# A change to a kernel

A Trainium2 kernel in raw Bass. Each change is traced through the code before it is run; then its result is given, and at the end why.

## The inputs

From the reference program:

~~~python
D_MODEL = 1024
BATCH = 1
SEQ = 256
DEPTH = 1
HEAD_DIM = 64
A_HEADS = 8
B_HEADS = 8
IDX_HEADS = 8
IDX_DIM = 64
DILATED_PATTERNS = ((128, 1), (512, 4), (2048, 16))
TOPK_MAX = 256
D_A = A_HEADS * HEAD_DIM
D_B = B_HEADS * HEAD_DIM
D_FF = ((8 * D_MODEL + 767) // 768) * 256
ROPE_THETA = 10000.0
RMS_EPS = 1e-6
BLOCK = 128
ATTN_SCALE = HEAD_DIM ** -0.5
IDX_SCALE = (IDX_DIM ** -0.5) * (IDX_HEADS ** -0.5)
IN_SPLITS = (D_A, D_A, D_A, D_B, HEAD_DIM, HEAD_DIM, IDX_HEADS * IDX_DIM, IDX_DIM, IDX_HEADS, D_MODEL, D_MODEL)
IN_OFFSETS = tuple(int(o) for o in np.cumsum(IN_SPLITS)[:-1])
D_IN = int(sum(IN_SPLITS))
MIX_WIDTH = D_MODEL
N_HEADS = (MIX_WIDTH // 2) // HEAD_DIM
N_KV_HEADS = 2
ATTN_WIDTH = N_HEADS * HEAD_DIM
KV_WIDTH = N_KV_HEADS * HEAD_DIM
CONV_CH = MIX_WIDTH - ATTN_WIDTH
CONV_GROUPS = CONV_CH // HEAD_DIM
CONV_W = 31
IN_WIDTH = ATTN_WIDTH + 2 * KV_WIDTH + 2 * CONV_CH
Q_BLOCK = 128
GRID_W = 64
ROPE_AXIS_DIM = HEAD_DIM // 2
def setup_inputs(seed=0):
    out = dict(first_inputs(seed))
    for name, value in second_inputs(seed + 1).items():
        if name != "x":
            out[name + "_2"] = value
    return out
def setup_inputs(seed=0):
    import zlib
    import numpy as np
    out = dict(_drawn_inputs(seed))
    spreads = {}
    factors = {'norm1_g_2': 3.384,
     'q_norm_g_2': 8.0,
     'k_norm_g_2': 8.0,
     'conv_b_2': 15.24,
     'conv_ln_g_2': 13.416,
     'conv_ln_b_2': 24.819,
     'norm2_g_2': 10.3,
     'final_g_2': 8.218}
    for name, (base, spread) in spreads.items():
        noise = np.random.default_rng([zlib.crc32(name.encode()), seed]).standard_normal(out[name].shape)
        drawn = base * np.exp(spread * noise) if base else spread * noise
        out[name] = __import__('jax').numpy.asarray(drawn.astype(out[name].dtype))
    for name, factor in factors.items():
        out[name] = (out[name] * factor).astype(out[name].dtype)
    return out
~~~

## The kernel

This version passes the check below. Parts that the changes do not touch are left out, as marked.

~~~python
from contextlib import ExitStack
import numpy as np
import concourse.bass as bass
from concourse import mybir
F32 = mybir.dt.float32
F32R = mybir.dt.float32r
U32 = mybir.dt.uint32
ALU = mybir.AluOpType
ACT = mybir.ActivationFunctionType
AX_X = mybir.AxisListType.X
P = 128
T = 256
TT = T // P
D = 1024
KD = D // P
HD = 64
NH = 8
FF = 2816
KF = FF // P
TOPK = 64
TAPS = 31
PAD = (TAPS - 1) // 2
POOL_TAPS = 17
PE_TAPS = 28
FIRST_TAPS = (1, 3)
TAP_BANK = (2, 0)
NKEY = 128
# ... lines 28 to 31 left out
ETOP = 16
NGATE = 2 * KD
CC = 4
EPS = 1e-6
NNORM = 6
TURNED = (0, 1, 3, 4)
SCALE = HD ** -0.5
# ... lines 39 to 43 left out
RING = 3
# ... lines 45 to 58 left out
    i, first = int(i), n - int(i)
# ... lines 60 to 72 left out
BRIDGE = {0: (0, 4, 4), 1: (8, 0, 5), 2: (18, 9, 2), 3: (8, 7, 5), "up": 5, "mean": 10, "branch": 8}
SMALL = 3 * HD + NH
C_ID, C_COS, C_SIN, C_ACOS, C_ASIN = 0, 128, 256, 384, 512
C_MEAN, C_IOTA, C_LOGC, C_CAUSAL = 640, 768, 784, 784 + 512
NCONST = 784 + 1024
G_NORM, G_QK, G_TAP, G_CONV, G_KEYS = 0, 32, 160, 160 + CC * TAPS, 160 + CC * TAPS + 3 * CC
NPARAM = G_KEYS + 2 * NKEY
# ... lines 80 to 82 left out
    half = HD // 2
# ... lines 84 to 91 left out
        row, col = (pos // 64).astype(np.float32)[:, None] * afreq, (pos % 64).astype(np.float32)[:, None] * afreq
# ... lines 93 to 108 left out
class Psum:
    POOLS = {"D": (0, 1, 2), "S": (3, 4), "T": (5, 6)}
    def __init__(self, banks, filled, emptied):
        self.banks, self.filled, self.emptied = banks, filled, emptied
        self.at, self.order, self.uses, self.turn = {}, [], [0] * 8, dict.fromkeys(self.POOLS, 0)
        self.started = 0
    def plan(self, pool, name, bank=None):
        if bank is None:
            bank = self.POOLS[pool][self.turn[pool] % len(self.POOLS[pool])]
            self.turn[pool] += 1
        self.at[name] = (bank, self.uses[bank])
        self.order.append(name)
        self.uses[bank] += 1
    def bank(self, name):
        return self.banks[self.at[name][0]]
    def start(self, pe, name, freed=None):
        assert self.order[self.started] == name, (self.order[self.started], name)
        self.started += 1
        b, n = self.at[name]
        if freed:
            pe.wait_ge(*freed)
        elif n:
            pe.wait_ge(self.emptied[b], n)
        return self.banks[b]
    def fill(self, ins, name):
        ins.then_inc(self.filled[self.at[name][0]], 1)
    def full(self, eng, name):
        b, n = self.at[name]
        eng.wait_ge(self.filled[b], n + 1)
        return self.banks[b]
    def empty(self, ins, name):
        ins.then_inc(self.emptied[self.at[name][0]], 1)
    def copied(self, eng, name):
        b, n = self.at[name]
        eng.wait_ge(self.emptied[b], n + 1)
# ... lines 144 to 154 left out
def halves_in_order(name):
    halves = [(t, half) for t in range(TT) for half in range(2)]
    return halves if name in (None, "down") else sorted(halves, key=lambda x: x[1])
def nkeys(kind, t):
    return TT if kind == "G" else t + 1
# ... lines 160 to 169 stand in the diff
                ps.plan("S", ("scores",) + units(kind)[s])
            if gate_beside(kind, s) is not None:
                ps.plan("D", ("gate", gate_beside(kind, s)))
# ... lines 173 to 203 left out
    attention("B")
    for c in range(KD):
# ... lines 206 to 213 stand in the diff
    for t in range(TT):
# ... lines 215 to 221 stand in the diff
        ps.plan(None, ("kv2", t), bank=3 + t)
    for t in range(TT):
        ps.plan(None, ("q2", t), bank=t)
# ... lines 225 to 243 left out
        for half in range(2):
            ps.plan(None, ("mix", t, half), bank=(0, 1, 2, 5)[t * 2 + half])
def kernel_body(nc, x_in, stream, consts_in, params_in, norm_final, norm2_g, final_g,
                           peer_u, peer_v, out):
    with ExitStack() as ctx:
        def sb(name, shape, dt=F32):
            return ctx.enter_context(nc.sbuf_tensor(name, shape, dt))
        def sem(name):
            return ctx.enter_context(nc.semaphore(name))
        slab = sb("slab", [P, SLAB])
        base = slab_base(nc, slab)
        def at(name, col, shape, dt=F32):
            assert col + int(np.prod(shape[1:])) <= SLAB, name
            return nc.alloc_sbuf_tensor_at(name, shape, dt, offset=base + 4 * col)
# ... lines 258 to 263 left out
        qT = {n: at(f"qT_{n}", q0 + i * D, [P, 4, T]) for i, n in enumerate(("qi", "qb", "qa", "ka"))}
        qT["q2"] = qT["qi"]
        kT = at("kT", q0 + 4 * D, [P, 2, T])
# ... lines 267 to 272 stand in the diff
        conv_in = at("conv_in", m0, [P, CC, T + 2 * PAD])
        conv_a = at("conv_a", m0 + 1144, [P, CC, T])
        conv_b = at("conv_b", m0 + 1144 + D, [P, CC, T])
# ... lines 276 to 289 left out
        X = at("residual", x0, [P, TT, D])
# ... lines 291 to 296 left out
        hn = at("hn", x0 + 8 * D, [P, TT, D])
        w0 = x0 + 10 * D
        S_sb = at("S_sb", w0, [P, 2, 512])
# ... lines 300 to 302 left out
        relu = at("relu", w0 + 3 * D, [P, 2, 512])
# ... lines 304 to 312 left out
        full = at("full", w0 + 5 * D + 512, [P, 4, 512])
        consts = sb("consts", [P, NCONST])
        params = sb("params", [P, NPARAM])
        gain2 = sb("gain2", [P, D])
# ... lines 317 to 319 left out
        sumsq = sb("sumsq", [P, 2, 2 * NNORM])
        var = sb("var", [P, 2 * NNORM])
        root = sb("root", [P, 2 * NNORM])
        rstd = sb("rstd", [P, 2 * NNORM])
        little = sb("little", [P, 24])
# ... lines 325 to 331 left out
        head_var = sb("head_var", [P, 2, NH])
        head_root = sb("head_root", [P, 2, NH])
# ... lines 334 to 346 left out
        gelu = sb("gelu", [P, ETOP])
# ... lines 348 to 353 stand in the diff
        def table(at, t, n=HD):
# ... lines 355 to 357 left out
        banks = []
        for b in range(6):
            banks.append(ctx.enter_context(nc.psum_tensor(f"bank{b}", [P, 512], F32)))
# ... lines 361 to 366 stand in the diff
        x_in_done = [sem(f"x_in{t}") for t in range(TT)]
# ... lines 368 to 377 left out
        normed = sem("normed")
# ... lines 379 to 389 left out
        ht_full = sem("ht_full")
# ... lines 391 to 397 left out
        head_sq_done = sem("head_sq_done")
        head_var_done = sem("head_var_done")
        head_root_done = sem("head_root_done")
# ... lines 401 to 406 stand in the diff
        lnorm_done = sem("lnorm_done")
        pool_step = sem("pool_step")
        tap_diag_done = sem("tap_diag_done")
        gained = sem("gained")
# ... lines 411 to 446 left out
        def _(sp):
# ... lines 448 to 470 left out
            for t in range(TT):
                for half in range(2):
                    cols = slice(half * 512, (half + 1) * 512)
                    sp.wait_ge(fout_done, 2 * t + half + 1)
                    sp.dma_start(out[t * P:(t + 1) * P, cols], X[:, t, cols]).then_inc(out_done, 16)
            sp.wait_ge(out_done, 2 * 16 * TT)
        @block.tensor
        def _(pe):
# ... lines 479 to 484 left out
            def high_part(name):
                pe.wait_ge(high_done, GRANULES.index(name) + 1)
            def low_part(name):
                n = GRANULES.index(name)
                if n < NGRAN - LATE:
                    pe.wait_ge(split_done, n + 1)
                else:
                    pe.wait_ge(late_split_done, n - (NGRAN - LATE) + 1)
# ... lines 493 to 505 left out
            yT = (yT_hi, yT_lo)
# ... lines 507 to 510 left out
            def normed_turn(i):
                begin, between, end = BRIDGE[i]
                keep_warm(begin)
                for half in range(2):
# ... lines 515 to 521 stand in the diff
                            k = 4 * half + c
# ... lines 523 to 528 stand in the diff
                def wait(half):
                    for t in range(TT):
# ... lines 531 to 555 stand in the diff
                        for t in range(TT):
# ... lines 557 to 566 stand in the diff
                n = GRANULES.index(gname)
                ws = [[w[n % RING][:, 0:KD * width].rearrange("p (k n) -> p k n", k=KD)[:, k] for k in range(KD)] for w in (w_hi, w_lo)]
                done = by_parts(gname, ws, source, range(KD), [bank[:, 0:width] for bank in opened], True, True)
# ... lines 570 to 584 left out
            def turn(source, name, n):
# ... lines 586 to 686 left out
            for c in range(KD):
                w = granule(f"up{c // 2}", KD)
                bank = ps.start(pe, ("up", c))
                for i in range(2):
                    part = [x[:, 4 * i:4 * i + 4, :] for x in w]
                    ins = channels(bank, i, part, (c % 2) * P, yT, range(4 * i, 4 * i + 4), 4 * i)
                ps.fill(ins, ("up", c))
# ... lines 694 to 712 stand in the diff
                                      cut(w, everything, i, slice(half * 512, (half + 1) * 512)), k == 0, k == KF - 1)
                        if j == KF // 2 - 1:
# ... lines 715 to 723 stand in the diff
                pair(f"conv{c}", ("conv", c))
            pe.wait_ge(rotated_done, 12)
            turn(lambda c: rotated[:, 0, c % 2, (c // 2) * P:(c // 2 + 1) * P], ("turn", "k2"), 4)
# ... lines 727 to 733 left out
            for c in range(CC):
                if c % 2 == 0:
# ... lines 736 to 749 stand in the diff
                ps.start(pe, ("out2", t, 0))
            half_sum(0)
            bank = ps.start(pe, ("var",))
# ... lines 753 to 808 left out
            for half in range(2):
                cols = slice(half * 512, (half + 1) * 512)
# ... lines 811 to 816 left out
        def _(act):
            activation = nc.scalar.activation
            steps = [0]
            def settle(ins):
                steps[0] += 1
                ins.then_inc(act_step, 1)
                act.wait_ge(act_step, steps[0])
# ... lines 824 to 827 left out
            def column(buf, n):
                return buf[:, n:n + 1]
            def square(source, t, half, n):
                settle(activation(full[:, 2 * t + half, :], source, ACT.Square, accum_out=sumsq[:, half, n:n + 1]))
            def first_part(n):
                settle(activation(column(var, n), sumsq[:, 0, n:n + 1], ACT.Copy, scale=1.0 / D, bias=EPS))
# ... lines 834 to 846 stand in the diff
                        ps.copied(act, (name, t, half))
                    n = TT * i + t
                    square(X[:, t, half * 512:(half + 1) * 512], t, half, n)
                    if half == 0:
                        first_part(n)
                        continue
                    root_of_sums(n)
                if i == 0:
# ... lines 855 to 879 stand in the diff
                    n = prepared[0]
# ... lines 881 to 885 left out
            def high_of_norm(i, halves=range(2)):
                for half in halves:
                    for t in range(TT):
                        piece = 2 * half + t
                        act.wait_ge(ht_full, 4 * i + piece + 1)
                        activation(hT_hi[:, 4 * half:4 * half + 4, t * P:(t + 1) * P],
                                   ps.bank(("norm", i, t, half))[:, :].rearrange("p (c t) -> p c t", c=4), ACT.Copy).then_inc(ht_high, 1)
# ... lines 893 to 904 left out
            def attention(kind, index, base):
                todo = units(kind)
                for s in range(len(todo) + 1):
                    if s < len(todo):
                        _, t, j = todo[s]
# ... lines 910 to 937 left out
            def sigmoid_of_gates(half):
# ... lines 939 to 941 left out
                activation(part, part, ACT.Sigmoid).then_inc(gate_done, 1)
# ... lines 943 to 971 left out
            for c in range(KD):
                act.wait_ge(merged_sum, c + 1)
                activation(merged_hi[:, c, :], ps.bank(("up", c))[:, 0:T], ACT.Copy).then_inc(merged_high, 1)
# ... lines 975 to 990 stand in the diff
                prepare(f"ffu{j}")
                if j:
                    high_of_ff(j - 1)
# ... lines 994 to 1003 stand in the diff
            for n in range(2 * TT):
                t = n % TT
                name, cols = (("kv2", t), 2 * HD) if n < TT else (("q2", t), NH * HD)
                prepare("kv" if n < TT else "q21")
# ... lines 1008 to 1017 stand in the diff
            prepare("conv3", RING)
            name = ("turn", "k2")
# ... lines 1020 to 1023 left out
            for half in range(2):
                act.wait_ge(center_done, half + 1)
                pair = slice(2 * half, 2 * half + 2)
                activation(conv_b[:, pair, :], conv_a[:, pair, :], ACT.Square).then_inc(square_done, 1)
            warm(ACT.Sqrt)
            act.wait_ge(lvar_done, 1)
            activation(rstd_c[:, 1, :], rstd_c[:, 0, :], ACT.Sqrt).then_inc(lroot_done, 1)
            warm(ACT.Silu)
            for half in range(2):
                act.wait_ge(lnorm_done, half + 1)
                for c in range(2 * half, 2 * half + 2):
                    ins = activation(conv_b[:, c, :], conv_a[:, c, :], ACT.Silu,
                                     bias=params[:, G_CONV + 2 * CC + c:G_CONV + 2 * CC + c + 1],
                                     scale=params[:, G_CONV + CC + c:G_CONV + CC + c + 1])
                settle(ins)
                activation(yT_hi[:, 4 + 2 * half:6 + 2 * half, :], conv_b[:, 2 * half:2 * half + 2, :], ACT.Copy).then_inc(conv_high, 1)
            act.dma_start(gain2[:, :], norm2_g).then_inc(gain2_done, 16)
# ... lines 1041 to 1098 left out
        def _(dve):
# ... lines 1100 to 1103 left out
            def settle(ins):
                steps[0] += 1
                ins.then_inc(dve_step, 1)
                if in_loop[0]:
                    dve.wait_ge(dve_step, loop_step)
                    dve.reg_add(loop_step, loop_step, 1)
                else:
                    dve.wait_ge(dve_step, steps[0])
            def column(buf, n):
                return buf[:, n:n + 1]
            def row(ap, n, width):
                return ap.unsqueeze(1).broadcast_to([P, n, width])
            def each(ap, n, width):
                return ap.unsqueeze(2).broadcast_to([P, n, width])
            def norm_scale(n, done):
                dve.wait_ge(root_done, done)
                settle(v.reciprocal(column(rstd, n), column(root, n)))
            def scaled_tokens(t, source, n):
                for half in range(2):
                    cols = slice(half * 512, (half + 1) * 512)
                    v.tensor_scalar(xs[:, t, cols], source[:, t, cols], column(rstd, n), None, ALU.mult).then_inc(normed, 1)
            def norm(i):
                for t in range(TT):
                    n = TT * TURNED[i] + t
                    norm_scale(n, n + 1)
                    scaled_tokens(t, X, n)
                if i == 0:
                    dve.wait_ge(consts_done, 16)
                turned_norm(i)
            def turned_norm(i):
                for half in range(2):
                    for t in range(TT):
                        bank = ps.full(dve, ("norm", i, t, half))
                        at = G_NORM + 8 * i + 4 * half
                        turned = bank[:, :].rearrange("p (c t) -> p c t", c=4)
                        v.tensor_tensor(turned, turned, each(params[:, at:at + 4], 4, P), ALU.mult).then_inc(ht_full, 1)
                    for t in range(TT):
                        low_of_norm(i, half, t)
            def low_of_norm(i, half, t):
                name = ("norm", i, t, half)
                where = (slice(None), slice(4 * half, 4 * half + 4), slice(t * P, (t + 1) * P))
# ... lines 1145 to 1152 stand in the diff
                    if then:
                        ps.copied(dve, (name, t, half))
                        then(t, slice(half * 512, (half + 1) * 512))
# ... lines 1156 to 1176 left out
            v.memset(little[:, 9:10], 1.0).then_inc(one_done, 1)
# ... lines 1178 to 1310 left out
            def normalise(kind, index, t):
# ... lines 1312 to 1317 left out
                v.tensor_tensor(y_tok[:, :].rearrange("p (h n) -> p h n", h=NH), y_bank[:, :].rearrange("p (h n) -> p h n", h=NH),
                                each(rden[:, index, t, :], NH, HD), ALU.mult).then_inc(y_emptied, 1)
# ... lines 1320 to 1325 left out
            for c in range(KD):
# ... lines 1327 to 1332 left out
                v.tensor_tensor(bank[:, 0:T], bank[:, 0:T], other, ALU.add).then_inc(merged_sum, 1)
# ... lines 1334 to 1346 stand in the diff
                part = full[:, j % 4, :]
                ps.empty(v.tensor_tensor(part, part, bank[:, :], ALU.mult), ("ffu", j))
                ps.copied(dve, ("ffu", j))
# ... lines 1350 to 1366 stand in the diff
                ins = v.tensor_scalar(X[:, t, :], hn[:, t, :], column(rstd, TT * 2 + t), None, ALU.mult)
            settle(ins)
            def head_norm(n, bank, heads):
                b = n % 2
                dve.wait_ge(head_sq_done, n + 1)
                settle(v.tensor_reduce(head_ss[:, b, 0:heads], relu[:, b, 0:heads * HD].rearrange("p (h w) -> p h w", w=HD), AX_X, ALU.add))
                v.tensor_scalar(head_var[:, b, 0:heads], head_ss[:, b, 0:heads], 1.0 / HD, EPS, ALU.mult, ALU.add).then_inc(head_var_done, 1)
                dve.wait_ge(head_root_done, n + 1)
# ... lines 1375 to 1379 left out
            def axial(t, heads, w, a, b):
# ... lines 1381 to 1385 left out
                    sine = turn_tab[:, t, 2 * w + 1, :].rearrange("p (g s w) -> p g s w", g=2, s=2)[:, g]
                    ins = v.tensor_tensor(five(b), five(z)[:, :, ::-1, :], sine.unsqueeze(1).broadcast_to([P, heads, 2, HD // 4]), ALU.mult)
# ... lines 1388 to 1398 stand in the diff
            conv_taps(8)
# ... lines 1400 to 1406 stand in the diff
                a, b = tmp[:, 1, 0:P], tmp[:, 1, P:2 * P]
                axial(t, 2, 1, a, b)
                pair = lambda ap: ap.rearrange("p (h w) -> p h w", h=2).unsqueeze(2).broadcast_to([P, 2, 2, HD])
                v.tensor_tensor(rotated[:, 0, t, 0:2 * P].rearrange("p (h s w) -> p h s w", h=2, s=2), pair(a), pair(b),
                                ALU.add).then_inc(rotated_done, 1)
# ... lines 1412 to 1414 left out
            for t in range(TT):
# ... lines 1416 to 1420 left out
                v.tensor_tensor(rotated[:, 1, t, :], rotated[:, 1, t, :], tmp[:, 1, :], ALU.add).then_inc(rotated_done, 1)
# ... lines 1422 to 1427 stand in the diff
            bank = ps.full(dve, ("mean",))
# ... lines 1429 to 1438 left out
            ps.empty(v.tensor_scalar(rstd_c[:, 0, :], bank[:, 0:T], EPS, None, ALU.add), ("var",))
# ... lines 1440 to 1443 left out
            for half in range(2):
                pair = conv_a[:, 2 * half:2 * half + 2, :]
                v.tensor_tensor(pair, pair, row(rstd_c[:, 0, :], 2, T), ALU.mult).then_inc(lnorm_done, 1)
# ... lines 1447 to 1589 left out
        def _(pool):
            def low_part(n, r):
                pool.wait_ge(high_done, n + 1)
                step = GRAIN // POOL_CUTS
                for i in range(POOL_CUTS):
                    cols = slice(i * step, (i + 1) * step)
                    ins = nc.gpsimd.tensor_tensor(w_lo[r][:, cols], raw[r][:, cols], w_hi[r][:, cols].bitcast(F32), ALU.subtract)
                ins.then_inc(split_done, 1)
# ... lines 1598 to 1607 left out
            done = 0
            for tap in range(TAPS - POOL_TAPS, TAPS):
                first = tap == TAPS - POOL_TAPS
                if not first:
                    pool.wait_ge(pool_step, done)
# ... lines 1613 to 1615 left out
                if not first:
                    pool.wait_ge(pool_step, done)
                    nc.gpsimd.tensor_tensor(conv_p[:, :], conv_p[:, :], conv_m[:, :], ALU.add).then_inc(pool_step, 1)
                    done += 1
# ... lines 1620 to 1626 stand in the diff
            u_count = pool.alloc_register("u_count")
            v_count = pool.alloc_register("v_count")
            def gather(table_in, rows, arrived, b, m, last=None):
                for i in range(2):
                    nc.gpsimd.indirect_dma_start(
                        rows[2 * m + i][:, :], None, table_in,
                        bass.IndirectOffsetOnAxis(ap=expert[:, b, 2 * m + i:2 * m + i + 1], axis=0)).then_inc(arrived[m] if i == 0 or last is None else last, 16)
# ... lines 1634 to 1681 left out
def kernel(**inputs):
# ... lines 1683 to 1689 left out
    granules = {}
# ... lines 1691 to 1701 left out
    down = chunked(a["w_down"][0])
# ... lines 1703 to 1705 left out
        both = [w_in2[:, at + c * P:at + (c + 1) * P] for at in (768, 1280)]
        granules[f"conv{c}"] = _blocks(np.concatenate(both, 1), T)[0]
    stream = np.stack([granules[n] for n in GRANULES])
    cols = lambda x: x.reshape(-1, P).T
    params = np.concatenate(
        [cols(a["norm_mix"]), cols(a["norm_ffn"]), cols(a["norm1_g_2"]), cols(a["norm2_g_2"]),
         np.broadcast_to(a["q_norm_g_2"], (P, HD)), np.broadcast_to(a["k_norm_g_2"], (P, HD)),
         a["conv_dw_2"][:, 0, :].T.reshape(CC, P, TAPS).transpose(1, 0, 2).reshape(P, CC * TAPS),
         cols(a["conv_b_2"]), cols(a["conv_ln_g_2"]), cols(a["conv_ln_b_2"]),
         a["peer_keys_2"].transpose(2, 0, 1).reshape(P, 2 * NKEY)], 1)
# ... lines 1716 to 1721 left out
    for name, x in arrays.items():
        sent[f"{name}_dram"] = np.ascontiguousarray(x)
        args.append(nc.dram_tensor(f"{name}_dram", x.shape, mybir.dt.from_np(x.dtype), kind="ExternalInput").ap())
    args.append(nc.dram_tensor("out_dram", (T, D), F32, kind="ExternalOutput").ap())
# ... lines 1726 to 1728 left out
~~~

## The check

Each version is built for the chip and then run in the instruction-level simulator with its race detector on. The run must end, and the outputs must be finite and agree with the reference within bounds. A version can fail by a data race, a semaphore race, a deadlock, NaN or inf, wrong values, a read of memory that it has not written, or a refusal by the build. The simulator fills memory that was never written with NaN and refuses most reads of bytes that still belong to an earlier tile.

## Change 1, to the kernel above

~~~diff
--- before.py
+++ after.py
@@ -160,10 +160,10 @@
 def scored_after(h):
     return {0: [0], 1: []}.get(h, [h - 1]) + ([h] if h == NH - 1 else [])
 def plan_psum(ps):
-    def norm(i):
+    def norm(i, banks=None):
         for half in range(2):
             for t in range(TT):
-                ps.plan("ST"[half], ("norm", i, t, half))
+                ps.plan("ST"[half], ("norm", i, t, half), bank=banks[2 * half + t] if banks else None)
     def attention(kind):
         for s in range(len(units(kind)) + 2):
             if s < 8:
@@ -206,8 +206,9 @@
         ps.plan("D", ("up", c))
     for half in range(2):
         for t in range(TT):
-            ps.plan("D", ("out", t, half))
-    norm(1)
+            ps.plan(None, ("out", t, half), bank=2 * half + t)
+    norm(1, (5, 6, 4, 0))
+    ps.turn["D"] = 1
     for j in range(KF // 2):
         ps.plan("D", ("ffg", j))
         ps.plan("D", ("ffu", j))
@@ -215,7 +216,7 @@
         for half in range(2):
             n = t * 2 + half
             ps.plan(None, ("down", t, half), bank=(0, 1, 2, 3)[n])
-    norm(2)
+    norm(2, (4, 5, 6, 2))
     for c in range(2):
         ps.plan(None, ("conv", c), bank=c)
     for t in range(TT):
@@ -267,6 +268,7 @@
         va = at("va", q0 + 4 * D + 512, [P, TT, 512])
         r0 = q0 + 4 * D + 512 + D
         rotated = at("rotated", r0, [P, 2, TT, 512])
+        root_home = at("root_home", r0, [P, 3 * T])
         yT_lo = at("yT_lo", r0, [P, KD, T], F32R)
         vb = at("vb", r0 + 2048, [P, TT, HD])
         v2 = at("v2", r0 + 2048 + 128, [P, TT, 2 * HD])
@@ -348,6 +350,8 @@
         mixw = sb("mixw", [P, ETOP])
         ident = consts[:, C_ID:C_ID + P]
         mean_w = consts[:, C_MEAN:C_MEAN + P]
+        root_diag, root_rows, gain_cols = root_home[:, 0:T], root_home[:, T:2 * T], root_home[:, 2 * T:2 * T + KD]
+        head_scale = little[:, 22:24]
         iota = consts[:, C_IOTA:C_IOTA + 16]
         final_gain = consts[:, C_LOGC:C_LOGC + D]
         keysT = params[:, G_KEYS:G_KEYS + 2 * NKEY].rearrange("p (w n) -> p w n", w=2)
@@ -361,6 +365,7 @@
         hn_tile = ctx.enter_context(nc.psum_tensor("bank6_7", [P, 1024], F32))
         banks += [hn_tile[:, 0:512], hn_tile[:, 512:1024]]
         y_bank = banks[7]
+        spread = banks[7][:, 0:T]
         ps = Psum(banks, filled, emptied)
         plan_psum(ps)
         weight_in = [sem(f"weight_in{r}") for r in range(RING)]
@@ -401,6 +406,11 @@
         conv_sig = sem("conv_sig")
         conv_done = sem("conv_done")
         center_done = sem("center_done")
+        root_diag_done = sem("root_diagonal_done")
+        spread_done = sem("root_spread_done")
+        ff_scaled = sem("gate_scaled")
+        conv_scaled = sem("conv_scaled")
+        columns_done = sem("norm_final_columns_in")
         square_done = sem("square_done")
         lvar_done = sem("lvar_done")
         lroot_done = sem("lroot_done")
@@ -515,7 +525,7 @@
                     for t in range(TT):
                         if half == 0 and t == 1:
                             keep_warm(between)
-                        pe.wait_ge(normed, 2 * TT * i + 2 * t + half + 1)
+                        pe.wait_ge(normed, 2 * TT * (i // 3) + 2 * t + half + 1)
                         name = ("norm", i, t, half)
                         bank = ps.start(pe, name)
                         for c in range(4):
@@ -523,6 +533,21 @@
                             ins = nc.tensor.transpose(bank[:, c * P:(c + 1) * P], xs[:, t, k * P:(k + 1) * P], ident)
                         ps.fill(ins, name)
                 keep_warm(end, banks[0] if i == 3 else y_bank)
+            def raw_turn(i, name, half):
+                for t in range(TT):
+                    ps.copied(pe, (name, t, half))
+                    norm_name = ("norm", i, t, half)
+                    bank = ps.start(pe, norm_name)
+                    for c in range(4):
+                        k = 4 * half + c
+                        ins = nc.tensor.transpose(bank[:, c * P:(c + 1) * P], X[:, t, k * P:(k + 1) * P], ident)
+                    ps.fill(ins, norm_name)
+            def spread_roots(n):
+                pe.wait_ge(root_diag_done, n)
+                for t in range(TT):
+                    cols = slice(t * P, (t + 1) * P)
+                    ins = mm(spread[:, cols], mean_w, root_diag[:, cols], start=True, stop=True)
+                ins.then_inc(spread_done, 1)
             def halves_of(fresh):
                 if fresh is None:
                     return [range(KD)]
@@ -531,25 +556,32 @@
                         ps.copied(pe, ("norm", fresh, t, half))
                     return range(4 * half, 4 * half + 4)
                 return (wait(half) for half in range(2))
-            def by_parts(name, ws, source, chunks, outs, first, last):
-                high_part(name)
-                for t, out_ap in enumerate(outs):
+            def by_parts(name, ws, source, chunks, outs, first, last, between=None):
+                def high_products(t):
                     for k, w in zip(chunks, ws[0]):
                         for x in source:
-                            mm(out_ap, x[:, k, t * P:(t + 1) * P], w, start=first and k == chunks[0] and x is source[0], stop=False)
+                            mm(outs[t], x[:, k, t * P:(t + 1) * P], w, start=first and k == chunks[0] and x is source[0], stop=False)
+                def low_products(t):
+                    for k, w in zip(chunks, ws[1]):
+                        ins = mm(outs[t], source[0][:, k, t * P:(t + 1) * P], w, start=False, stop=last and k == chunks[-1])
+                    return ins
+                high_part(name)
+                high_products(0)
+                if between:
+                    low_part(name)
+                    done = [low_products(0)]
+                    between(done[0])
+                    high_products(1)
+                    return done + [low_products(1)]
+                high_products(1)
                 low_part(name)
-                done = []
-                for t, out_ap in enumerate(outs):
-                    for k, w in zip(chunks, ws[1]):
-                        ins = mm(out_ap, source[0][:, k, t * P:(t + 1) * P], w, start=False, stop=last and k == chunks[-1])
-                    done.append(ins)
-                return done
-            def wide(name, source, banks_of, half, first, last):
+                return [low_products(0), low_products(1)]
+            def wide(name, source, banks_of, half, first, last, between=None):
                 n = GRANULES.index(name)
                 ws = [[w[n % RING][:, :].rearrange("p (g k n) -> p k g n", g=2, k=4)[:, k] for k in range(4)] for w in (w_hi, w_lo)]
                 outs = [bank[:, :].rearrange("p (g n) -> p g n", g=2) for bank in banks_of]
-                return by_parts(name, ws, source, range(4 * half, 4 * half + 4), outs, first, last)
-            def tokens(name, granules, source, tail=(), fresh=None, parts=None):
+                return by_parts(name, ws, source, range(4 * half, 4 * half + 4), outs, first, last, between)
+            def tokens(name, granules, source, tail=(), fresh=None, parts=None, between=None):
                 opened = [ps.start(pe, (name, t) + tail) for t in range(TT)]
                 for half, gname in enumerate(granules):
                     if fresh is not None:
@@ -557,10 +589,10 @@
                             ps.copied(pe, ("norm", fresh, t, half))
                     if parts:
                         parts(half)
-                    done = wide(gname, source, opened, half, half == 0, half == 1)
+                    done = wide(gname, source, opened, half, half == 0, half == 1, between if half else None)
                     if half == 0:
                         partly_read(gname, done[1])
-                for t in range(TT):
+                for t in range(1 if between else 0, TT):
                     ps.fill(done[t], (name, t) + tail)
             def narrow(name, gname, source, width):
                 opened = [ps.start(pe, (name, t)) for t in range(TT)]
@@ -694,19 +726,26 @@
             def merged_half(half):
                 for c in range(4 * half, 4 * half + 4):
                     ps.copied(pe, ("up", c))
+            def first_half_of_norm(ins):
+                ps.fill(ins, ("out", 0, 1))
+                raw_turn(1, "out", 0)
             for half in range(2):
                 tokens("out", (f"wo{2 * half}", f"wo{2 * half + 1}"), (merged_hi, merged_lo), tail=(half,),
-                       parts=None if half else merged_half)
-            normed_turn(1)
+                       parts=None if half else merged_half, between=first_half_of_norm if half else None)
+            raw_turn(1, "out", 1)
             for j in range(KF // 2):
                 pair(f"ffg{j}", ("ffg", j), fresh=None if j else 1)
                 pair(f"ffu{j}", ("ffu", j))
+                if j == 0:
+                    spread_roots(1)
             accs = [[ps.start(pe, ("down", t, half)) for half in range(2)] for t in range(TT)]
             for j in range(KF // 2):
                 w = granule(f"dn{j}", 2)
                 pe.wait_ge(ff_done, j + 1)
-                for t in range(TT):
-                    for half in range(2):
+                for t, half in halves_in_order(None if j < KF // 2 - 1 else "last"):
+                    if j == KF // 2 - 1 and (t, half) == (1, 1):
+                        raw_turn(2, "down", 0)
+                    for _ in range(1):
                         for i in range(2):
                             k = 2 * j + i
                             ins = mm3(accs[t][half][:, :], cut((ff_hi, ff_lo), everything, k, slice(t * P, (t + 1) * P)),
@@ -715,9 +754,10 @@
                             ps.fill(ins, ("down", t, half))
                 if j < KF // 2 - 1:
                     partly_read(f"dn{j}", ins)
-            normed_turn(2)
+            raw_turn(2, "down", 1)
             for c in range(2):
                 pair(f"conv{c}", ("conv", c), fresh=None if c else 2)
+            spread_roots(2)
             narrow("kv2", "kv", hT, T)
             tokens("q2", ("q20", "q21"), hT)
             for c in range(2, CC):
@@ -736,14 +776,14 @@
                     pe.wait_ge(conv_done, c // 2 + 1)
                 ins = mm(bank[:, 0:T], mean_w, conv_a[:, c, :], start=c == 0, stop=c == CC - 1)
             ps.fill(ins, ("mean",))
-            def half_sum(q):
+            def half_sum(q, between=None):
                 half = q // 2
                 opened = [ps.bank(("out2", t, q % 2)) for t in range(TT)]
-                done = wide(f"wp{q}", yT, opened, half, half == 0, half == 1)
+                done = wide(f"wp{q}", yT, opened, half, half == 0, half == 1, between)
                 if half == 0:
                     partly_read(f"wp{q}", done[1])
                 else:
-                    for t in range(TT):
+                    for t in range(1 if between else 0, TT):
                         ps.fill(done[t], ("out2", t, q % 2))
             for t in range(TT):
                 ps.copied(pe, ("y", "G", t))
@@ -834,13 +874,13 @@
             def root_of_sums(n):
                 activation(column(root, n), sumsq[:, 1, n:n + 1], ACT.Sqrt, scale=1.0 / D,
                            bias=column(var, n)).then_inc(root_done, 1)
-            def norm_sums(i, name=None):
-                if i:
+            def norm_sums(i, name=None, halves=range(2)):
+                if i and 0 in halves:
                     warm(ACT.Sqrt)
-                else:
+                elif i == 0:
                     act.wait_ge(one_done, 1)
                     activation(little[:, 10:11], little[:, 9:10], ACT.Sqrt)
-                for t, half in halves_in_order(name):
+                for t, half in [x for x in halves_in_order(name) if x[1] in halves]:
                     if name is None:
                         act.wait_ge(x_in_done[t], 16)
                     else:
@@ -855,25 +895,32 @@
                     prepare("qi0", 0)
             def both_sums():
                 warm(ACT.Sqrt)
-                for t, half in halves_in_order("down"):
+                def of_residual(t, half):
                     first, second = TT * 2 + t, TT * 3 + t
-                    cols = slice(half * 512, (half + 1) * 512)
                     ps.copied(act, ("down", t, half))
-                    square(X[:, t, cols], t, half, first)
+                    square(X[:, t, half * 512:(half + 1) * 512], t, half, first)
                     if half == 0:
                         first_part(first)
                         settle(activation(column(var, second), sumsq[:, 0, first:first + 1], ACT.Copy, scale=EPS / D, bias=EPS * EPS))
                     else:
                         settle(activation(column(var, second), sumsq[:, 1, first:first + 1], ACT.Identity, scale=EPS / D,
                                           bias=column(var, second)))
-                    act.wait_ge(gained, 2 * t + half + 1)
-                    square(hn[:, t, cols], t, half, second)
-                    if half == 0:
-                        settle(activation(column(var, second), sumsq[:, 0, second:second + 1], ACT.Identity, scale=1.0 / D,
-                                          bias=column(var, second)))
-                    else:
-                        root_of_sums(second)
-                        root_of_sums(first)
+                for t in range(TT):
+                    of_residual(t, 0)
+                high_of_norm(2)
+                for t in range(TT):
+                    first, second = TT * 2 + t, TT * 3 + t
+                    of_residual(t, 1)
+                    for half in range(2):
+                        act.wait_ge(gained, 2 * t + half + 1)
+                        square(hn[:, t, half * 512:(half + 1) * 512], t, half, second)
+                        if half == 0:
+                            settle(activation(column(var, second), sumsq[:, 0, second:second + 1], ACT.Identity, scale=1.0 / D,
+                                              bias=column(var, second)))
+                    root_of_sums(second)
+                    settle(activation(head_scale[:, t:t + 1], sumsq[:, 1, second:second + 1], ACT.Identity, scale=1.0 / D,
+                                      bias=column(var, second)))
+                    root_of_sums(first)
             prepared = [0]
             def prepare(name, ahead=RING - 1):
                 while prepared[0] <= min(GRANULES.index(name) + ahead, NGRAN - 1):
@@ -975,16 +1022,19 @@
                 if c % 2:
                     prepare(f"up{c // 2}", RING)
             prepare("wo3")
-            norm_sums(1, "out")
+            norm_sums(1, "out", [0])
+            high_of_norm(1)
+            norm_sums(1, "out", [1])
             act.dma_start(gain2[:, :], norm_final).then_inc(norm_final_done, 16)
-            high_of_norm(1)
+            act.dma_start(gain_cols[:, :], norm_final[0:1, :].rearrange("o (c p) -> p (o c)", p=P), allow_slow_non_contiguous=True).then_inc(columns_done, 16)
             def high_of_ff(j):
                 act.wait_ge(ff_full, j + 1)
                 activation(ff_hi[:, 2 * j:2 * j + 2, :], full[:, j % 4, :].rearrange("p (c t) -> p c t", c=2),
                            ACT.Copy).then_inc(ff_high, 1)
             for j in range(KF // 2):
                 prepare(f"ffg{j}")
-                bank = ps.full(act, ("ffg", j))
+                bank = ps.bank(("ffg", j))
+                act.wait_ge(ff_scaled, j + 1)
                 if j >= 4:
                     act.wait_ge(ff_done, j - 3)
                 ps.empty(activation(full[:, j % 4, :], bank[:, :], ACT.Silu), ("ffg", j))
@@ -994,10 +1044,10 @@
             high_of_ff(KF // 2 - 1)
             prepare(f"dn{KF // 2 - 1}")
             both_sums()
-            high_of_norm(2)
             def gate_of_conv(c):
                 prepare(f"conv{c}")
-                bank = ps.full(act, ("conv", c))
+                bank = ps.bank(("conv", c))
+                act.wait_ge(conv_scaled, c + 1)
                 activation(conv_b[:, c, :], bank[:, T:2 * T], ACT.Sigmoid).then_inc(conv_sig, 1)
             gate_of_conv(0)
             gate_of_conv(1)
@@ -1008,10 +1058,12 @@
                 bank = ps.full(act, name)
                 if n >= 2:
                     act.wait_ge(head_var_done, n - 1)
-                activation(relu[:, n % 2, 0:cols], bank[:, 0:cols], ACT.Square).then_inc(head_sq_done, 1)
+                act.wait_ge(root_diag_done, 2)
+                activation(relu[:, n % 2, 0:cols], bank[:, 0:cols], ACT.Square, scale=column(rstd, TT * 3 + t)).then_inc(head_sq_done, 1)
                 act.wait_ge(head_var_done, n + 1)
                 nh = cols // HD
-                activation(head_root[:, n % 2, 0:nh], head_var[:, n % 2, 0:nh], ACT.Sqrt).then_inc(head_root_done, 1)
+                activation(head_root[:, n % 2, 0:nh], head_var[:, n % 2, 0:nh], ACT.Sqrt,
+                           scale=head_scale[:, t:t + 1]).then_inc(head_root_done, 1)
             gate_of_conv(2)
             gate_of_conv(3)
             warm(ACT.Exp)
@@ -1145,8 +1197,33 @@
                 dve.wait_ge(ht_high, 4 * i + 2 * half + t + 1)
                 ps.empty(v.tensor_tensor(hT_lo[where], ps.bank(name)[:, :].rearrange("p (c t) -> p c t", c=4),
                                          hT_hi[where].bitcast(F32), ALU.subtract), name)
-            def residual(name, then=None):
-                for t, half in halves_in_order(name):
+            def gain_of_norm(i, half, t):
+                bank = ps.full(dve, ("norm", i, t, half))
+                at = G_NORM + 8 * i + 4 * half
+                columns = gain_cols[:, 4 * half:4 * half + 4] if i == 2 else params[:, at:at + 4]
+                turned = bank[:, :].rearrange("p (c t) -> p c t", c=4)
+                v.tensor_tensor(turned, turned, each(columns, 4, P), ALU.mult).then_inc(ht_full, 1)
+            def raw_norm(i, name, add):
+                for part in ((0, 0), (1, 0), (0, 1)):
+                    add(*part)
+                for half in range(2):
+                    if half:
+                        add(1, 1)
+                    for t in range(TT):
+                        gain_of_norm(i, half, t)
+                    for t in range(TT):
+                        low_of_norm(i, half, t)
+            def diagonal_of_roots(n):
+                for t in range(TT):
+                    ins = v.tensor_scalar(root_diag[:, t * P:(t + 1) * P], ident, column(rstd, n + t), float(CC * P), ALU.mult, ALU.mult)
+                ins.then_inc(root_diag_done, 1)
+            def copy_spread(n, home):
+                dve.wait_ge(spread_done, n)
+                settle(v.tensor_copy(home, spread))
+            def spread_of(home):
+                return row(home, 2, T)
+            def residual(name, then=None, parts=None):
+                for t, half in parts or halves_in_order(name):
                     bank = ps.full(dve, (name, t, half))
                     part = X[:, t, half * 512:(half + 1) * 512]
                     ps.empty(v.tensor_tensor(part, part, bank[:, :], ALU.add), (name, t, half))
@@ -1334,13 +1411,23 @@
                 if c:
                     low_of_merged(c - 1)
             low_of_merged(KD - 1)
-            residual("out")
-            norm(1)
+            raw_norm(1, "out", lambda t, half: residual("out", parts=[(t, half)]))
+            for t in range(TT):
+                norm_scale(TT + t, TT + t + 1)
+            diagonal_of_roots(TT)
+            def scale_gate(j):
+                bank = ps.full(dve, ("ffg", j))
+                both = bank[:, :].rearrange("p (c t) -> p c t", c=2)
+                v.tensor_tensor(both, both, spread_of(root_rows), ALU.mult).then_inc(ff_scaled, 1)
             def low_of_ff(j):
                 dve.wait_ge(ff_high, j + 1)
                 part = (slice(None), slice(2 * j, 2 * j + 2))
                 v.tensor_tensor(ff_lo[part], full[:, j % 4, :].rearrange("p (c t) -> p c t", c=2),
                                 ff_hi[part].bitcast(F32), ALU.subtract).then_inc(ff_done, 1)
+            dve.wait_ge(columns_done, 16)
+            settle(v.tensor_tensor(gain_cols[:, :], gain_cols[:, :], params[:, G_NORM + 2 * KD:G_NORM + 3 * KD], ALU.mult))
+            copy_spread(1, root_rows)
+            scale_gate(0)
             for j in range(KF // 2):
                 bank = ps.full(dve, ("ffu", j))
                 ps.copied(dve, ("ffg", j))
@@ -1350,17 +1437,26 @@
                 v.memset(flag[:, :], 0.0).then_inc(ff_full, 1)
                 if j:
                     low_of_ff(j - 1)
+                if j < KF // 2 - 1:
+                    scale_gate(j + 1)
             low_of_ff(KF // 2 - 1)
             for i in range(PE_TAPS):
                 ins = v.tensor_scalar(tap_diag[i], ident, tap_weight(TAPS - PE_TAPS + i, 3), None, ALU.mult)
             ins.then_inc(tap_diag_done, 1)
+            def add_down(t, half):
+                bank = ps.full(dve, ("down", t, half))
+                part = X[:, t, half * 512:(half + 1) * 512]
+                ps.empty(v.scalar_tensor_tensor(part, bank[:, :], column(rstd, TT + t), part, ALU.mult, ALU.add), ("down", t, half))
+            raw_norm(2, "down", add_down)
             dve.wait_ge(norm_final_done, 16)
-            residual("down", then=lambda t, cols: v.tensor_tensor(hn[:, t, cols], X[:, t, cols], gain2[:, cols],
-                                                                  ALU.mult).then_inc(gained, 1))
+            for t in range(TT):
+                for half in range(2):
+                    cols = slice(half * 512, (half + 1) * 512)
+                    ps.copied(dve, ("down", t, half))
+                    v.tensor_tensor(hn[:, t, cols], X[:, t, cols], gain2[:, cols], ALU.mult).then_inc(gained, 1)
             for t in range(TT):
                 norm_scale(TT * 3 + t, TT * 2 + 2 * t + 1)
-                scaled_tokens(t, hn, TT * 3 + t)
-            turned_norm(2)
+            diagonal_of_roots(TT * 3)
             dve.wait_ge(root_done, TT * 4)
             settle(v.reciprocal(rstd[:, TT * 2:TT * 3], root[:, TT * 2:TT * 3]))
             for t in range(TT):
@@ -1388,11 +1484,18 @@
                 settle(ins)
             settle(v.memset(conv_in[:, :, 0:PAD], 0.0))
             settle(v.memset(conv_in[:, :, PAD + T:], 0.0))
+            def conv_scale(c):
+                bank = ps.full(dve, ("conv", c))
+                both = bank[:, :].rearrange("p (c t) -> p c t", c=2)
+                v.tensor_tensor(both, both, spread_of(S_sb[:, 0, 0:T]), ALU.mult).then_inc(conv_scaled, 1)
             def conv_input(c):
-                bank = ps.full(dve, ("conv", c))
+                bank = ps.bank(("conv", c))
                 dve.wait_ge(conv_sig, c + 1)
                 ps.empty(v.tensor_tensor(conv_in[:, c, PAD:PAD + T], bank[:, 0:T], conv_b[:, c, :], ALU.mult), ("conv", c))
                 ps.copied(dve, ("conv", c))
+            copy_spread(2, S_sb[:, 0, 0:T])
+            conv_scale(0)
+            conv_scale(1)
             conv_input(0)
             conv_taps(lead)
             conv_input(1)
@@ -1400,7 +1503,7 @@
             for t in range(TT):
                 bank = ps.full(dve, ("kv2", t))
                 dve.wait_ge(head_sq_done, t + 1)
-                v.tensor_copy(v2[:, t, :], bank[:, 2 * HD:4 * HD])
+                v.tensor_scalar(v2[:, t, :], bank[:, 2 * HD:4 * HD], column(rstd, TT * 3 + t), None, ALU.mult)
                 ins = head_norm(t, bank, 2)
                 ps.empty(ins, ("kv2", t))
                 ps.copied(dve, ("kv2", t))
@@ -1422,6 +1525,7 @@
                 rotated_count[0] += 1
                 dve.wait_ge(rotated_done, rotated_count[0])
             for c in range(2, CC):
+                conv_scale(c)
                 conv_input(c)
                 conv_taps(4)
             attention("G", 2, None)
@@ -1620,7 +1724,7 @@
             low_parts(before, NGRAN - LATE - 2)
             pool.wait_ge(gain2_done, 16)
             for t in range(TT):
-                pool.wait_ge(normed, 2 * TT * len(TURNED) - 2 * TT + 2 * t + 2)
+                pool.wait_ge(normed, 2 * TT + 2 * t + 2)
                 nc.gpsimd.tensor_tensor(hn[:, t, :], xs[:, t, :], gain2[:, :], ALU.mult).then_inc(hn_done, 1)
             for n in range(NGRAN - LATE - 2, NGRAN - LATE):
                 low_part(n, n % RING)
~~~

### Trace

1. The hunks, in order.
- `plan_psum`: `norm` takes banks; out goes to bank 2*half+t; norm 1 goes to (5,6,4,0), norm 2 to (4,5,6,2); `ps.turn["D"] = 1`.
- `root_home`, 768 columns at r0: `root_diag` 0:256, `root_rows` 256:512, `gain_cols` 512:520. `head_scale = little[:, 22:24]`. `spread` is bank 7.
- Five semaphores are added.
- PE: the `normed` count uses `i // 3`; `raw_turn` and `spread_roots` are added; `by_parts`, `wide`, `tokens` and `half_sum` gain `between`; the last down trip is sorted by half.
- ACT: `norm_sums` is split by halves, `both_sums` is reordered, a column DMA is added, `ff_scaled` and `conv_scaled` waits replace fulls, and head norms are scaled.
- DVE: `raw_norm`, diagonals, spread copies, gate and conv scaling, `add_down`, scaled v2.
- Pool: a new `normed` count.

2. Does the start order still satisfy `assert self.order[self.started] == name`? The plan gives out (0,0),(1,0),(0,1),(1,1), then norm 1 half 0 t0,t1, half 1 t0,t1. PE opens out half 0, then both of half 1, then `raw_turn(1,"out",0)` inside `between`, then half 1. These agree. For norm 2 the four down banks open first, then halves 0 and 1, then conv. These agree too.

3. Banks. Out (0,0),(1,0),(0,1),(1,1) sit in 0,1,2,3; norm 1 in 5,6,4 and 0. Bank 0 is reused only after `emptied`, through the wait in `start`. The first ff groups are ffg0 bank 1, ffu0 bank 2, ffg1 bank 0, each behind an `emptied` wait. Down is (0,0)0,(0,1)1,(1,0)2,(1,1)3; norm 2's last part takes bank 2, that is down (1,0), already added. Skipping the S and T turns twice over drops two turns each time, so their parity holds.

4. `normed`. Only norms 0 and 3 now call `scaled_tokens`, four increments each, 8 in all. PE waits `2*TT*(i//3)+2*t+half+1`: 1..4 for i=0, 5..8 for i=3. Pool waits 6 and 8. The counts match. `ht_full` still rises by four per norm, in the order half, t, which is ACT's `4*i + piece + 1`.

5. Is there a cycle in norm 1? PE fills out half 0, finishes out (0,1), fills it in `first_half_of_norm`, and waits for copies of (0,0),(1,0). DVE adds (0,0),(1,0),(0,1), all filled before or at that point. PE transposes half 0 and completes (1,1). DVE gains half 0, then `low_of_norm` waits `ht_high`. ACT reaches `high_of_norm(1)` after squaring half 0 only, so it supplies this. ACT then waits for half 1's gains, which need `add(1,1)` and PE, not ACT's half 1 sums. No cycle.

6. Is there one in the ff start? ACT blocks on `ff_scaled` 1, which needs `copy_spread(1)`, hence `spread_roots(1)` after ffu0. The weights of ffu0 come from `prepare("wo3")`, which reaches two granules ahead and so covers ffu0 if ffg0 and ffu0 follow wo3. The root needs `root_done` 3 and 4, which ACT gave before its loop. A middle trip, j=5: ACT's Silu needs `ff_scaled` 6, given at the end of DVE's trip 4; DVE's `low_of_ff(4)` needs `ff_high` 5, issued after that Silu. The last trip scales nothing. It drains.

7. Norm 2. In the last down trip (0,0),(1,0),(0,1) are filled, then `raw_turn(2,"down",0)` waits for the first two adds. DVE adds precisely these three first. ACT squares half 0 of both tokens, runs `high_of_norm(2)`, and later waits `gained`, which DVE gives after `raw_norm`. Roots arrive second 5, first 6, second 7, first 8; `norm_scale` waits 5 and 7, then `TT * 4`. Closed.

8. Conv start: ACT in `gate_of_conv(0)` waits `conv_scaled` 1, which needs `copy_spread(2)`, after PE's conv0 and conv1. conv1 lies within the reach of `prepare("conv0")`. `root_diag_done` 2 comes from DVE with no need of the gates. For conv 2 and 3, DVE formerly waited there for `conv_sig`; its added `ps.full` needs only PE. No cycle.

9. Arithmetic. `spread` is mean_w times diag(rstd*512); `mean_w` averages CC*P=512 channels, so each row holds rstd by token. The gate is scaled, up is left raw, and `add_down` multiplies by rstd[TT+t]: silu(rg)·(u)·r is right. Norm 2 uses the columns norm_final·norm1_g (G_NORM + 16). Head norm squares bank·rstd, adds EPS, then takes the root of head_var times head_scale; head_scale is 1/rstd², so dividing the raw bank by it gives the correctly normalised head. v2 is multiplied by rstd.

10. Could r0 be overwritten while in use? yT_lo's last printed earlier readers are the up matmuls, before out. The column DMA is issued after ACT waited for the out copies. `rotated[:, 0, t]` is written after `ps.full` of kv2, hence after `spread_roots(2)` read root_diag; root_rows and gain_cols are read earlier on the same DVE, and its waits on ACT work behind those reads (`ps.copied` of ffg behind `ff_scaled`, `ht_high` behind `ht_full`) cover them. Placement of ff_hi, ff_lo, merged and hT is left out, as are other users of `little` 22:24.

11. Bank 7: the second spread write waits `root_diag_done` 2, which DVE issues after the settled first copy. The second diagonal write follows DVE's wait for `spread_done` 1. The later printed y_bank use, in attention G, depends on DVE's rotated work after copy two. The callers of the remaining `keep_warm` are left out.

12. X is overwritten by `add_down` and by the hn scaling. PE's transposes are covered by DVE's full waits, ACT's squares by `root_done` 4 and 8. In `add_down` the only PSUM input is the bank; `scale_gate` and `conv_scale` also have one each, as the Trainium skill's PSUM page requires, and their writes are fp32.

13. Same-engine reads after writes. The Trainium skill's Vector page warns that the drain does not make them safe. hn reads X after `ps.copied`; rstd is settled; conv_input reads the scaled bank after `conv_sig`, which follows `conv_scaled`; spread homes are settled; gain_cols are settled after `columns_done` 16. ACT's head_scale is settled, and rstd is read behind `root_diag_done` 2. `S_sb` must last until `conv_scale(3)`; the printed head-norm code uses relu, tmp and rotated, while lines 1375-1379 are left out.

14. The column DMA: source [128,8] with steps 1 and 128, destination [128,8], 1024 short descriptors, well under the limit. The (o c) merge holds with o of size 1.

15. Weighed up, every printed count, bank and dependency closes. The riskiest new access is `root_home` laid over yT_lo and rotated, closed by `ps.full(dve, ("kv2", t))` and by the out copies. What remains is unseen aliasing. The forecast is a pass.

Verdict before the run: it passes the check (chance of passing: 77 in 100).

### Result

The version passed the check. It also gave the right result on a Trainium2 chip.

## Why change 1 passed

A near version read memory that it had not written, or went out of bounds:

~~~text
RuntimeError: Attempt to read data for sbuf tensor relu_120 (id: 78) accessed memory that's potentially conflicting with
  - ff_lo_126 (line 258, 
~~~

From that version to this one:

~~~diff
--- before.py
+++ after.py
@@ -269,4 +269,5 @@
         r0 = q0 + 4 * D + 512 + D
         rotated = at("rotated", r0, [P, 2, TT, 512])
+        root_home = at("root_home", r0, [P, 3 * T])
         yT_lo = at("yT_lo", r0, [P, KD, T], F32R)
         vb = at("vb", r0 + 2048, [P, TT, HD])
@@ -350,6 +351,5 @@
         ident = consts[:, C_ID:C_ID + P]
         mean_w = consts[:, C_MEAN:C_MEAN + P]
-        root_diag = relu[:, 0, 0:T]
-        gain_cols = relu[:, 0, T:T + KD]
+        root_diag, root_rows, gain_cols = root_home[:, 0:T], root_home[:, T:2 * T], root_home[:, 2 * T:2 * T + KD]
         head_scale = little[:, 22:24]
         iota = consts[:, C_IOTA:C_IOTA + 16]
@@ -526,5 +526,5 @@
                         if half == 0 and t == 1:
                             keep_warm(between)
-                        pe.wait_ge(normed, 2 * TT * i + 2 * t + half + 1)
+                        pe.wait_ge(normed, 2 * TT * (i // 3) + 2 * t + half + 1)
                         name = ("norm", i, t, half)
                         bank = ps.start(pe, name)
@@ -1419,5 +1419,5 @@
                 bank = ps.full(dve, ("ffg", j))
                 both = bank[:, :].rearrange("p (c t) -> p c t", c=2)
-                v.tensor_tensor(both, both, spread_of(relu[:, 1, 0:T]), ALU.mult).then_inc(ff_scaled, 1)
+                v.tensor_tensor(both, both, spread_of(root_rows), ALU.mult).then_inc(ff_scaled, 1)
             def low_of_ff(j):
                 dve.wait_ge(ff_high, j + 1)
@@ -1427,5 +1427,5 @@
             dve.wait_ge(columns_done, 16)
             settle(v.tensor_tensor(gain_cols[:, :], gain_cols[:, :], params[:, G_NORM + 2 * KD:G_NORM + 3 * KD], ALU.mult))
-            copy_spread(1, relu[:, 1, 0:T])
+            copy_spread(1, root_rows)
             scale_gate(0)
             for j in range(KF // 2):
@@ -1725,5 +1725,5 @@
             pool.wait_ge(gain2_done, 16)
             for t in range(TT):
-                pool.wait_ge(normed, 2 * TT * len(TURNED) - 2 * TT + 2 * t + 2)
+                pool.wait_ge(normed, 2 * TT + 2 * t + 2)
                 nc.gpsimd.tensor_tensor(hn[:, t, :], xs[:, t, :], gain2[:, :], ALU.mult).then_inc(hn_done, 1)
             for n in range(NGRAN - LATE - 2, NGRAN - LATE):
~~~

It could most easily have broken in where the reciprocal-root diagonal, its spread rows and the gain columns live while the feed-forward runs. `root_home = at("root_home", r0, [P, 3 * T])` puts them over `rotated` and `yT_lo`. In the printed code the last reads of `yT_lo` before the feed-forward are the `up` matmuls; `half_sum` reads it again only much later. These precede `out` on the PE, whose copies ACT awaits before the column DMA. The next printed `rotated[:, 0, t, ...]` write follows `ps.full(dve, ("kv2", t))`, and `kv2` comes after `spread_roots(2)` on the PE. So the region is free between.

The near version used `relu` instead, with `scale_gate` reading `relu[:, 1, 0:T]`. Its message names a read of `relu` conflicting with `ff_lo`: the two share bytes. The read is likely a `scale_gate(j + 1)` issued after `low_of_ff` had written `ff_lo`; the message does not name the instruction. The deciding rule, a refused read of bytes now held by another tensor, is the check's; the overlap comes from the message, since `ff_lo`'s placement is left out.

The other differing lines mend the `normed` counts. With two scaled norms giving 8 increments, the old PE waits for i = 3 (13 to 16) and Pool waits (14 and 16) could not be met; the near run stopped before showing this (not run).

The trace in hindsight. The forecast was right. Step 10 decided it, by following the `r0` bytes from the `up` matmuls to the first `rotated` write; step 4 recounted `normed` correctly at 8, with waits 5 to 8 and 6 and 8. Step 4 rests on the left-out call of norm 3, step 9 on the left-out value of `mean_w`, and steps 10, 11 and 13 on left-out placements and users of `little`, `S_sb` and bank 7; the pass settles these doubts for the simulator, and the chip run gave the right result.

To carry over. When a change gives new scratch values a home inside an overlaid slab, list every tensor sharing those bytes and check that none is written between the scratch's first write and last read. When a change removes producers from a counted semaphore, recount every remaining wait on it.
